# A change to a kernel

A Trainium2 kernel in Tile for eight cores. Each change is traced through the code before it is run; then its result is given, and at the end why.

## The inputs

From the reference program:

~~~python
D_MODEL = 1024
BATCH = 1
SEQ = 512
DEPTH = 2
SSD_HEADS = 16
SSD_HEAD_DIM = 64
SSD_INNER = SSD_HEADS * SSD_HEAD_DIM
SSD_GROUPS = 2
SSD_STATE = 128
SSD_CONV = 4
SSD_CHUNK = 128
SSD_CONV_CH = SSD_INNER + 2 * SSD_GROUPS * SSD_STATE
SB_HEADS = 16
SB_HEAD_DIM = 64
SB_INNER = SB_HEADS * SB_HEAD_DIM
SB_BLOCK = 128
HY_SPLITS = [SSD_INNER, SSD_INNER + SSD_CONV_CH, SSD_INNER + SSD_CONV_CH + SSD_HEADS,
             SSD_INNER + SSD_CONV_CH + SSD_HEADS + SB_INNER,
             SSD_INNER + SSD_CONV_CH + SSD_HEADS + 2 * SB_INNER]
HY_IN_COLS = SSD_INNER + SSD_CONV_CH + SSD_HEADS + 3 * SB_INNER
HY_MIX = SSD_INNER + SB_INNER
ML_HEADS = 8
ML_QK_DIM = 64
ML_V_DIM = 128
ML_QK = ML_HEADS * ML_QK_DIM
ML_V = ML_HEADS * ML_V_DIM
ML_CHUNK = 128
ML_GATE_CAP = 15.0
ML_SPLITS = [ML_QK, 2 * ML_QK, 2 * ML_QK + ML_V, 2 * ML_QK + 2 * ML_V,
             2 * ML_QK + 2 * ML_V + ML_HEADS]
ML_IN_COLS = 2 * ML_QK + 2 * ML_V + 2 * ML_HEADS
D_FF = 2816
~~~

The reference program's inputs, by name, type and shape, before any split over the cores:

~~~text
x: bfloat16 [1, 512, 1024]
norm_w: bfloat16 [2, 2, 1024]
hy_in_w: bfloat16 [1, 1024, 5648]
ssd_conv_w: bfloat16 [1, 4, 1536]
ssd_conv_b: bfloat16 [1, 1536]
ssd_dt_bias: bfloat16 [1, 16]
ssd_a_log: bfloat16 [1, 16]
ssd_d: bfloat16 [1, 16]
ssd_norm_w: bfloat16 [1, 1024]
sb_q_norm_w: bfloat16 [1, 64]
sb_k_norm_w: bfloat16 [1, 64]
hy_out_w: bfloat16 [1, 2048, 1024]
ml_in_w: bfloat16 [1, 1024, 3088]
ml_i_b: bfloat16 [1, 8]
ml_f_b: bfloat16 [1, 8]
ml_norm_w: bfloat16 [1, 1024]
ml_out_w: bfloat16 [1, 1024, 1024]
ffn_up_w: bfloat16 [2, 1024, 5632]
ffn_conv_w: bfloat16 [2, 3, 5632]
ffn_conv_b: bfloat16 [2, 5632]
ffn_down_w: bfloat16 [2, 2816, 1024]
~~~

## The kernel

This version passes the check below. Parts that the changes do not touch are left out, as marked.

~~~python
from concourse import mybir
import concourse.bass as bass
A = mybir.ActivationFunctionType
O = mybir.AluOpType
BF = mybir.dt.bfloat16
F32 = mybir.dt.float32
S8 = ("core_a", "core_b", "hbm")
NEG = -1e30
G8 = [list(range(8))]
UNITS = [[[(0, 0, 0, 256), (1, 256, 128, 128)]],
         [[(2, 0, 256, 256), (3, 256, 384, 128)], [(0, 0, 256, 256), (1, 256, 256, 256)]]]
AG = "R p f -> S p R f"
# ... lines 13 to 25 left out
def kernel(tc, ins, outs):
    nc = tc.nc
    V, P, T, SP, G = nc.vector, nc.scalar, nc.tensor, nc.sync, nc.gpsimd
    out = outs[0]
    x = ins["x"][0]
    def after(later, earlier, cls=mybir.DependencyClass.NoSync):
        tc.add_manual_dep(later.ins, earlier.ins.name, mybir.DependencyInfo(cls, mybir.DependencyReason.DATA), reason="order")
    with tc.sbuf_pool(name="cst", bufs=1) as cst, tc.sbuf_pool(name="wts", bufs=1) as wts, \
# ... lines 34 to 37 left out
        def wf():
            return wfp.tile([128, 512], F32, name="wf", tag="wf")
# ... lines 40 to 44 left out
        for H in range(2):
# ... lines 46 to 53 left out
        P.dma_start(out=pr0[0:8, :], in_=nw[0].rearrange("(k c) -> k c", k=8))
# ... lines 55 to 57 left out
        def wload(name, off, n, src, dst=None):
# ... lines 59 to 74 left out
        xown = big.tile([128, 4, 128], BF, name="xown")
# ... lines 76 to 80 left out
        def load_ffn(l):
            if l == 0:
                u = wts.tile([128, 8, 2, 352], BF, name=f"wup{l}")
            else:
                u = hyt[:].rearrange("p i f -> p (i f)")[:, 0:5632].rearrange("p (k g c) -> p k g c", k=8, g=2)
            src = ins["ffn_up_w"][l].rearrange("(k p) c -> p k c", p=128)
            r = []
            for gv in range(2):
                r.append(SP.dma_start(out=u[:, :, gv, :], in_=src[:, :, bass.ds(pid * 352 + 2816 * gv, 352)]))
            d = wts.tile([128, 8, 3, 128], BF, name=f"wdn{l}")
            ds_ = ins["ffn_down_w"][l].rearrange("(r q) c -> q r c", q=352)
            for j in range(3):
                n = 128 if j < 2 else 96
                r.append(SP.dma_start(out=d[0:n, :, j, :], in_=ds_[j * 128:j * 128 + n, :, :]))
            return u, d, r
        def load_ml():
# ... lines 97 to 99 left out
            r.append(wload("", pid * 128 + 1024, 128, mlw, dst=wvg[:, :, 0:128])[1])
            r.append(wload("", pid + 3072, 1, mlw, dst=wvg[:, :, 128:129])[1])
            r.append(wload("", pid + 3080, 1, mlw, dst=wvg[:, :, 129:130])[1])
            wqk = wts.tile([128, 8, 128], BF, name="wqk")
            r.append(wload("", pid * 64, 64, mlw, dst=wqk[:, :, 0:64])[1])
            r.append(wload("", pid * 64 + 512, 64, mlw, dst=wqk[:, :, 64:128])[1])
            wo, d = wload("wo", pid * 128 + 2048, 128, mlw)
            r.append(d)
            wml = wts.tile([128, 8, 128], BF, name="wml")
            r.append(SP.dma_start(out=wml[:], in_=ins["ml_out_w"][0].rearrange("(k p) c -> p k c", p=128)))
            return wvg, wqk, wo, wml, r
        def const(name, fill, dt, sel=None):
            c = cst.tile([128, 128], dt, name=name)
            G.memset(c[:], fill)
            if sel:
                pat, cm, op, f = sel
                G.affine_select(out=c[:], in_=c[:], pattern=[[pat, 128]], compare_op=op, fill=f, base=0, channel_multiplier=cm)
# ... lines 117 to 119 left out
        blk = cst.tile([128, 128], BF, name="blk")
        G.memset(blk[:], 0.0)
        G.memset(blk[0:64, 0:64], 1.0)
        G.memset(blk[64:128, 64:128], 1.0)
        eps = cst.tile([128, 1], F32, name="eps")
        G.memset(eps[:], 1e-6)
        mhalf = cst.tile([128, 2], F32, name="mhalf")
        G.memset(mhalf[:], -0.5)
        cw, cb = ins["ssd_conv_w"][0], ins["ssd_conv_b"]
        g4 = pida // 4
        P.dma_start(out=prc[0:4, 1:3, :], in_=cw[:, 1024:1536].rearrange("t (n g c) -> t n g c", n=2, g=2)[:, :, bass.ds(g4, 1), :].rearrange("t n o c -> t n (o c)"))
        P.dma_start(out=prc[4:5, 1:3, :], in_=cb[:, 1024:1536].rearrange("t (n g c) -> t n g c", n=2, g=2)[:, :, bass.ds(g4, 1), :].rearrange("t n o c -> t n (o c)"))
        P.dma_start(out=prc[0:4, 0, :], in_=cw[:, bass.ds(pida * 128, 128)])
        P.dma_start(out=prc[4:5, 0, :], in_=cb[:, bass.ds(pida * 128, 128)])
        for i, nm in ((0, "sb_q_norm_w"), (1, "sb_k_norm_w")):
            G.dma_start(out=pr1[i:i + 1, :].rearrange("o (h c) -> o h c", h=2), in_=ins[nm][0:1, :].unsqueeze(1).to_broadcast([1, 2, 64]))
        for i, nm in ((0, "ssd_dt_bias"), (2, "ssd_a_log"), (4, "ssd_d"), (6, "ml_i_b"), (7, "ml_f_b")):
            G.dma_start(out=hrow[:, i:i + (2 if i < 6 else 1)], in_=ins[nm][0:1, :])
        pidg = G.partition_id()
        G.dma_start(out=pr3[0:1, :], in_=ins["ssd_norm_w"][:, :])
        G.dma_start(out=pr3[1:2, :], in_=ins["ml_norm_w"][:, :])
        G.dma_start(out=pr3[2:6, :], in_=nw[:, bass.ds(pidg * 128, 128)])
        fcw, fcb = ins["ffn_conv_w"], ins["ffn_conv_b"]
        for l in range(2):
            G.dma_start(out=prf[0:6, l, :], in_=fcw[l].rearrange("t (g c) -> (t g) c", g=2)[:, bass.ds(pidg * 352, 352)])
            G.dma_start(out=prf[6:8, l, :], in_=fcb[l].rearrange("(g c) -> g c", g=2)[:, bass.ds(pidg * 352, 352)])
# ... lines 146 to 152 left out
        def params(rows, n, nm, w=128, behind=None):
            p = ps(BF, (128, 64))
            i = T.transpose(p[0:w, 0:n], rows, ident[0:n, 0:n])
            if behind is not None:
                after(i, behind)
            r = cst.tile([128, n], F32, name=nm)
# ... lines 159 to 161 left out
        def ex(name):
            return [big.tile([128, 8, 256], BF, name=f"{name}{H}") for H in range(2)]
        eSB, eSSD, eHa, eHb = ex("eSB"), ex("eSSD"), ex("eHa"), ex("eHb")
        dgt = big.tile([128, 9, 128], BF, name="dgt")
        xnb = big.tile([128, 32, 128], BF, name="xnb")
        xnT = xnb[:].rearrange("p i n -> p (i n)").rearrange("p (k f) -> p k f", k=8)
        eH = [eHa, eHb, eHa]
        eSt = [big.tile([8, 4, 256], BF, name=f"eSt{H}") for H in range(2)]
        eY = eSB
        shared = [*eSB, *eSSD, *eHa, *eHb, *eSt] + [eG[j][H] for j in range(3) for H in range(2)]
        for H in range(2):
            ss = wk.tile([128, 2], F32, name="ss")
            P.activation(eG[0][H][:].rearrange("p r f -> p (r f)")[:, 0:1024], xt[H][:, 0, :], A.Square, accum_out=ss[:, 0:1])
            V.scalar_tensor_tensor(out=eG[1][H][:].rearrange("p r f -> p (r f)")[:, 0:1024], in0=xt[H][:, 1, :], scalar=1.0, in1=xt[H][:, 1, :], op0=O.mult, op1=O.mult, accum_out=ss[:, 1:2])
            for tt in range(2):
                t = 2 * H + tt
                l1 = wk.tile([128, 1], F32, name="l1")
                P.activation(l1[:], ss[:, tt:tt + 1], A.Ln, scale=1.0 / 1024, bias=eps[:])
                rs = wk.tile([128, 1], F32, name="rs1")
                P.activation(rs[:], l1[:], A.Exp, scale=-0.5)
                xn = eHa[H][:].rearrange("p r f -> p (r f)")[:, tt * 1024:(tt + 1) * 1024]
                V.tensor_scalar(out=xn, in0=xt[H][:, tt, :], scalar1=rs[:], scalar2=None, op0=O.mult)
# ... lines 184 to 186 left out
                V.tensor_tensor(out=xnT[:, 0:5, t * 128:(t + 1) * 128], in0=p[:, 0:5, :],
                                in1=prm0[:, 0:5].unsqueeze(2).to_broadcast([128, 5, 128]), op=O.mult)
                for k in range(5, 8):
                    P.activation(xnT[:, k, t * 128:(t + 1) * 128], p[:, k, :], A.Copy, scale=prm0[:, k:k + 1])
        with tc.manual_schedule(engines={mybir.EngineType.PE, mybir.EngineType.Activation, mybir.EngineType.DVE}), \
                tc.collective(replica_groups=G8, shared_outs=[e[:] for e in shared], sems=36) as cc:
            sems = list(cc.sems)
            def bcast(dst, src, pat=AG):
# ... lines 195 to 203 stand in the diff
                P.activation(row[:], p[0:1, 0:256], A.Copy)
                bcast(eSt[H][:, slot, :], row[:], "R p f -> S (R p) f")
            def rstd(H, slot):
                p = ps()
                T.matmul(p[:, 0:256], ones[0:8, :], eSt[H][:, slot, :], start=True, stop=True)
                for tt in range(2):
                    T.matmul(p[:, 256 + tt:257 + tt], eSt[H][:, slot, tt * 128:(tt + 1) * 128], ones[0:8, 0:1], start=True, stop=True)
                r = wk.tile([128, 258], F32, name="rsf", bufs=2)
                P.activation(r[:], p[:, 0:258], A.Ln, scale=1.0 / 1024, bias=eps[:])
                P.activation(r[:], r[:], A.Exp, scale=-0.5)
                return r[:, 256:258], r[:, 0:256]
            def rstd_pool(H, slot):
                p = ps()
                for tt in range(2):
                    T.matmul(p[:, tt:tt + 1], eSt[H][:, slot, tt * 128:(tt + 1) * 128], ones[0:8, 0:1], start=True, stop=True)
                ms = wk.tile([128, 2], F32, name="ms", bufs=4)
                V.tensor_scalar(out=ms[:], in0=p[:, 0:2], scalar1=1.0 / 1024, scalar2=1e-6, op0=O.mult, op1=O.add)
                rc = wk.tile([128, 2], F32, name="rc", bufs=4)
                G.tensor_tensor(out=rc[:], in0=ms[:], in1=mhalf[:], op=O.pow)
                d = wk.tile([128, 2, 128], BF, name="rsd")
                for tt in range(2):
                    V.tensor_scalar(out=d[:, tt, :], in0=ident[:], scalar1=rc[:, tt:tt + 1], scalar2=None, op0=O.mult)
                return d
            def rstd_pool_row(d):
                p2 = ps()
                T.matmul(p2[:, 0:256], ones[:], d[:].rearrange("p t n -> p (t n)"), start=True, stop=True)
                rs = wk.tile([128, 256], BF, name="rs", bufs=2)
                P.activation(rs[:], p2[:, 0:256], A.Copy)
                return rs[:]
            def rsqrt(ap, scale, dt):
                ln = wf()
                P.activation(ln[:], ap, A.Ln, scale=scale, bias=eps[:])
                rs = wf() if dt == F32 else wb()
                i = P.activation(rs[:], ln[:], A.Exp, scale=-0.5)
# ... lines 238 to 240 left out
            qws = cst.tile([128, 1], F32, name="qws")
            V.tensor_scalar(out=qws[:], in0=prm[:, 0:1], scalar1=0.125, scalar2=None, op0=O.mult)
            diags = big.tile([128, 12, 128], BF, name="diags")
            for i in (4, 5, 6, 7, 8, 9, 10, 11, 0, 1, 2, 3):
                V.tensor_scalar(out=diags[:, i, :], in0=ident[:], scalar1=pconv[i // 4][:, i % 4:i % 4 + 1], scalar2=None, op0=O.mult)
# ... lines 246 to 253 left out
            hbf = cst.tile([128, 8], F32, name="hbf")
            aneg = cst.tile([128, 2], F32, name="aneg")
            dcol = cst.tile([128, 1], F32, name="dcol")
            v = big.tile([128, 4, 128], BF, name="v")
            dtr = wk.tile([128, 4, 2], F32, name="dtr")
            def qk_sq(p):
                sq = wb()
                P.activation(sq[:], p[:], A.Square)
                return sq
            def qk_norm(p, sq, col, nm):
                p2 = ps()
                T.matmul(p2[:], blk[:], sq[:], start=True, stop=True)
                rs, i = rsqrt(p2[:], 1.0 / 64, F32)
                o = big.tile([128, 512], BF, name=nm)
                V.scalar_tensor_tensor(out=o[:], in0=p[:], scalar=col, in1=rs[:], op0=O.mult, op1=O.mult)
                return o, i
            def v_half(hf):
# ... lines 271 to 276 left out
                V.tensor_tensor(out=dtr[:, 2 * hf:2 * hf + 2, :], in0=p[:, :, 128:130],
                                in1=hbf[:, 0:2].unsqueeze(1).to_broadcast([128, 2, 2]), op=O.add)
# ... lines 279 to 288 left out
            i_an = P.activation(aneg[:], hbf[:, 2:4], A.Exp)
            V.tensor_scalar(out=aneg[:], in0=aneg[:], scalar1=-1.0, scalar2=None, op0=O.mult)
            v_half(0)
            kT, last_nle = qk_norm(pk, sq_k, prm[:, 1:2], "kT")
            after(last_nle, i_an)
            v_half(1)
            def conv_in(w):
                p = projT(w)
                u = wk.tile([128, 515], BF, name="u")
# ... lines 298 to 300 left out
            def conv_mm(i, u):
                p2 = ps()
                for tap in range(4):
                    T.matmul(p2[:], diags[:, 4 * i + tap, :], u[:, tap:tap + 512], start=(tap == 0), stop=(tap == 3))
                return p2
            def ffn_params(l, eng):
                prmf[l] = [params(prf[:, l, j * 128:j * 128 + (128 if j < 2 else 96)], 8, f"prmf{l}{j}", 128 if j < 2 else 96) for j in range(3)]
                dgf[l] = dgt if l == 0 else xnb[:, 0:9, :]
                for j in range(3):
                    n = 128 if j < 2 else 96
                    for i in range(3):
                        eng.tensor_scalar(out=dgf[l][0:n, i * 3 + j, 0:n], in0=ident[0:n, 0:n], scalar1=prmf[l][j][0:n, 2 * i:2 * i + 1], scalar2=None, op0=O.mult)
            prmf, dgf = {}, {}
            conv = {}
            uB = conv_in(wB)
            dt_ = wk.tile([128, 4, 2], F32, name="dt_")
            sp_ins = [P.activation(dt_[:], dtr[:], A.Softplus)]
            after(sp_ins[0], last_nle)
            da = wk.tile([128, 4, 2], F32, name="da")
            V.tensor_tensor(out=da[:], in0=dt_[:], in1=aneg[:].unsqueeze(1).to_broadcast([128, 4, 2]), op=O.mult)
            pre = wk.tile([128, 4, 2], F32, name="pre")
            V.memset(pre[:, 0, :], 0.0)
            for t in range(1, 4):
                V.tensor_tensor(out=pre[:, t, :], in0=pre[:, t - 1, :], in1=da[:, t - 1, :], op=O.add)
            def cum(zp, unit, sps, fresh):
                first = fresh
                for i, off, t0, n in unit:
                    T.matmul(zp[:, off:off + n], Lneg[:], sps[i][0], start=first, stop=False, skip_group_check=True)
                    first = False
# ... lines 330 to 376 left out
            def sb_mm(H, h, ysb, ws):
                hs = slice(64 * h, 64 * h + 64)
                first = True
                for unit, w in ws:
                    for i, off, t0, n in reversed(unit):
                        c0 = t0 - 256 * H
                        T.matmul(ysb[hs, c0:c0 + n], v[:, i, hs], w[:, off:off + n], start=first, stop=True, skip_group_check=True)
                        first = False
# ... lines 385 to 390 left out
            def dt_cum():
# ... lines 392 to 395 left out
                V.tensor_scalar(out=nA[:], in0=Acol[:], scalar1=-1.0, scalar2=None, op0=O.mult)
            def dec_diag(H):
                d = wf()[:].rearrange("p (h t n) -> p h t n", h=2, t=2)
                G.tensor_tensor(out=d[:], in0=identf[:].unsqueeze(1).unsqueeze(1).to_broadcast([128, 2, 2, 128]),
                                in1=Acol[:, :, 2 * H:2 * H + 2].unsqueeze(3).to_broadcast([128, 2, 2, 128]), op=O.mult)
# ... lines 401 to 409 left out
            def dec_exp(H, row, rm, order):
                res = []
                for unit in UNITS[H]:
                    pair = []
                    for h in range(2):
                        dc = wf()
                        for i, off, t0, n in unit:
                            c0 = h * 256 + t0 - 256 * H
                            o = off
                            if t0 == i * 128:
                                last = P.activation(dc[:, off:off + 128], rm[:, c0:c0 + 128], A.Exp, bias=nA[:, h, i:i + 1])
                                for e in order:
                                    after(last, e)
                                c0, o, n = c0 + 128, off + 128, n - 128
                            if n > 0:
                                last = P.activation(dc[:, o:o + n], row[:, c0:c0 + n], A.Exp, bias=nA[:, h, i:i + 1])
                                for e in order:
                                    after(last, e)
                        pair.append(dc)
                    res.append(pair)
# ... lines 430 to 435 left out
            def ssd_m(H, ui, p, dec):
                N = sum(u[3] for u in UNITS[H][ui])
                ms = []
                for h in range(2):
                    m = wb()
                    V.tensor_tensor(out=m[:, 0:N], in0=p[:, 0:N], in1=dec[ui][h][:, 0:N], op=O.mult)
                    ms.append(m)
                return ms
            def ssd_mm(H, ui, yss, ms):
                for h in range(2):
                    hs = slice(64 * h, 64 * h + 64)
                    for idx, (i, off, t0, n) in enumerate(UNITS[H][ui]):
                        c0 = t0 - 256 * H
                        T.matmul(yss[hs, c0:c0 + n], xdt[:, i, hs], ms[h][:, off:off + n], start=(ui == 0 and idx == 0), stop=True, skip_group_check=True)
            def ssd_send(H, yss):
                cs = slice(256 * H, 256 * H + 256)
                yv = wf()
                V.scalar_tensor_tensor(out=yv[:, 0:256], in0=xsT[:, cs], scalar=dcol[:], in1=yss[:, 0:256], op0=O.mult, op1=O.add)
                V.tensor_tensor(out=yv[:, 0:256], in0=yv[:, 0:256], in1=zs[:, cs], op=O.mult)
                yb = big.tile([128, 256], BF, name=f"yssb{H}")
                V.tensor_scalar(out=yb[:], in0=yv[:, 0:256], scalar1=pc(0), scalar2=None, op0=O.mult)
# ... lines 457 to 491 left out
            ffn_params(0, V)
# ... lines 493 to 497 left out
            for i, nm in ((1, "BT"), (2, "CT"), (0, "xsT")):
                o = big.tile([128, 512], BF, name=nm)
                silu.append((o, P.activation(o[:], conv[i][:], A.Silu, bias=pconv[i][:, 4:5])))
            BT, CT, xsT = [o for o, _ in silu]
            zs = big.tile([128, 512], BF, name="zs")
            P.activation(zs[:], pz[:], A.Silu)
            P.preload_act_table_set("natural_log_exp_and_others")
# ... lines 505 to 509 left out
            xdt = big.tile([128, 4, 128], BF, name="xdt")
            V.tensor_tensor(out=xdt[:].rearrange("p t (h d) -> p t h d", h=2), in0=xp[:].rearrange("p t (h d) -> p t h d", h=2),
                            in1=dt_[:].unsqueeze(3).to_broadcast([128, 4, 2, 64]), op=O.mult)
# ... lines 513 to 515 left out
            ssd_mm(0, 0, yss, msA)
            yvA = ssd_send(0, yss)
            msB = ssd_m(1, 0, cbB, decB)
            msB1 = ssd_m(1, 1, cbB1, decB)
# ... lines 520 to 530 stand in the diff
                    T.matmul(pB[:, tt * 128:(tt + 1) * 128], xown[:, 2 * H + tt, :], ident[:], start=(tt == 0), stop=False, skip_group_check=True)
                for r in range(8):
                    T.matmul(pB[:, 0:256], why[:, 8 + r, :], eSB[H][:, r, :], start=False, stop=(r == 7), skip_group_check=True)
                return pB
            def out0_A(H, pB):
# ... lines 536 to 538 left out
                _, rs = rstd(H, 0)
                h = big.tile([128, 256], F32, name=f"hres{H}")
                tmp = wf()
                V.tensor_tensor(out=tmp[:, 0:256], in0=pA[:, 0:256], in1=rs, op=O.mult)
                V.tensor_tensor(out=h[:], in0=pB[:, 0:256], in1=tmp[:, 0:256], op=O.add)
                send_h(H, 0, 1, h, 3)
                return h
# ... lines 546 to 552 stand in the diff
                def rstd(s):
                    _, s.rs = rstd(s.H, s.slot)
                def rstd_p1(s):
                    s.d = rstd_pool(s.H, s.slot)
                def rstd_p2(s):
                    s.rs = rstd_pool_row(s.d)
                def up(s, j):
                    H, l = s.H, s.l
                    n = 128 if j < 2 else 96
                    p = ps(F32, (128, 2, 256))
# ... lines 563 to 569 stand in the diff
                    n = 128 if j < 2 else 96
                    u, pm = uf[j], prmf[l][j]
                    c = ps()
# ... lines 573 to 585 stand in the diff
                        s.pd = ps()
# ... lines 587 to 617 stand in the diff
                return h
            vx = big.tile([128, 4, 132], BF, name="vx")
            G.memset(vx[:, :, 128:129], 1.0)
            zeros = cst.tile([128, 256], F32, name="zeros")
            G.memset(zeros[:], 0.0)
# ... lines 623 to 636 stand in the diff
                    s.ts = slice(2 * H, 2 * H + 2)
                def rstd(s):
                    s.rc, s.rs = rstd(s.H, s.slot)
                def proj(s):
                    H, e, rc = s.H, s.e, s.rc
                    s.pv = p = ps(F32, (128, 2, 256))
                    for tt in range(2):
                        for k in range(8):
                            T.matmul(p[:, tt, 0:130], e[:, k, tt * 128:(tt + 1) * 128], wvg[:, k, :], start=(k == 0), stop=(k == 7))
                    s.gt = gt = wk.tile([128, 2, 2], F32, name="gt")
                    for tt in range(2):
                        V.scalar_tensor_tensor(out=gt[:, tt, :], in0=p[:, tt, 128:130], scalar=rc[:, tt:tt + 1], in1=hbf[:, 6:8], op0=O.mult, op1=O.add)
                    for tt in range(2):
                        s.first = P.activation(vx[:, 2 * H + tt, 0:128], p[:, tt, 0:128], A.Copy, scale=rc[:, tt:tt + 1])
                def gates(s):
                    gt = s.gt
                    V.tensor_scalar(out=gt[:], in0=gt[:], scalar1=500.0, scalar2=None, op0=O.min)
                    mact(gt[:], gt[:], A.Exp, scale=2.0 / 15.0)
                    V.tensor_scalar(out=gt[:], in0=gt[:], scalar1=1.0, scalar2=None, op0=O.add)
                    V.reciprocal(gt[:], gt[:])
                    s.cap = cap = wk.tile([128, 2, 2], F32, name="cap")
                    V.tensor_scalar(out=cap[:], in0=gt[:], scalar1=-30.0, scalar2=15.0, op0=O.mult, op1=O.add)
                    s.lf = lf = wk.tile([128, 2], F32, name="lf")
                    mact(lf[:], cap[:, :, 1], A.Exp, scale=-1.0)
                    mact(lf[:], lf[:], A.Ln, bias=1.0)
                def qko(s):
                    H, e = s.H, s.e
                    p = ps()
                    for k in range(8):
                        T.matmul(p[:, 0:256], wqk[:, k, :], e[:, k, :], start=(k == 0), stop=(k == 7))
# ... lines 667 to 679 stand in the diff
                    mact(g_, g_, A.Exp, scale=-1.0)
                def c1(s):
                    H, lf, ts = s.H, s.lf, s.ts
                    pre = wk.tile([128, 3], F32, name="prel")
                    if H == 0:
                        V.memset(pre[:, 0:1], 0.0)
                    else:
                        V.tensor_copy(pre[:, 0:1], carry["sum"])
                    for tt in range(2):
                        V.tensor_tensor(out=pre[:, tt + 1:tt + 2], in0=pre[:, tt:tt + 1], in1=lf[:, tt:tt + 1], op=O.add)
                    carry["sum"] = pre[:, 2:3]
                    pb = ps()
                    T.matmul(pb[:, 0:2], U[:], lf[:], start=True, stop=False)
                    T.matmul(pb[:, 0:2], onesf[:], pre[:, 0:2], start=False, stop=True)
                    s.nB = nB = wk.tile([128, 2], F32, name="nB")
                    V.tensor_copy(nB[:], pb[:, 0:2])
                    V.tensor_tensor(out=ucol[:, ts], in0=s.cap[:, :, 0], in1=nB[:], op=O.add)
# ... lines 697 to 702 stand in the diff
                    H = s.H
                    s.Mrow = Mrow = big.tile([128, 256], F32, name=f"Mrow{H}")
                    V.tensor_tensor_scan(out=Mrow[:], data0=s.ur[:, 0:256], data1=zeros[:], initial=(0.0 if H == 0 else carry["M"]), op0=O.max, op1=O.max)
                    carry["M"] = Mrow[:, 255:256]
                    md = wf()[:, 0:256].rearrange("p (t n) -> p t n", t=2)
                    V.tensor_tensor(out=md, in0=Mrow[:].rearrange("p (t n) -> p t n", t=2),
                                    in1=maskA[:].unsqueeze(1).to_broadcast([128, 2, 128]), op=O.subtract)
# ... lines 710 to 715 stand in the diff
                        for i, off, t0, n in unit:
                            c0 = t0 - 256 * H
                            o = off
                            if t0 == i * 128:
                                mact(dc[:, off:off + 128], md[:, c0 // 128, :], A.Exp, scale=-1.0, bias=ucol[:, i:i + 1])
                                c0, o, n = c0 + 128, off + 128, n - 128
# ... lines 722 to 729 stand in the diff
                    s.sws = {}
                    for ui, unit in enumerate(UNITS[H]):
                        N = sum(u[3] for u in unit)
                        p = ps()
                        for i, off, t0, n in unit:
                            c0 = t0 - 256 * H
                            T.matmul(p[:, off:off + n], mk[:, i * 128:(i + 1) * 128], s.mq[:, c0:c0 + n], start=True, stop=True)
                        m = wb()
                        V.tensor_tensor(out=m[:, 0:N], in0=p[:, 0:N], in1=s.decs[ui][:, 0:N], op=O.mult)
                        for i, off, t0, n in unit:
                            s.sws[i] = (m, off, t0)
                def nm(s):
                    H = s.H
                    num = ps(F32, (128, 2, 256))
                    for tt in range(2):
                        t = 2 * H + tt
                        for i in range(t + 1):
                            m, off, t0 = s.sws[i]
                            c = off + t * 128 - t0
                            T.matmul(num[:, tt, 0:129], m[:, c:c + 128], vx[:, i, 0:129], start=(i == 0), stop=(i == t))
                    ssn = wk.tile([128, 2], F32, name="ssn")
                    den = wk.tile([128, 2], F32, name="den")
                    mact(den[:], num[:, :, 128], A.Abs)
                    for tt in range(2):
                        jk = wk.tile([128, 128], BF, name="jk")
                        mact(jk[:], num[:, tt, 0:128], A.Square, accum_out=ssn[:, tt:tt + 1])
                    V.tensor_tensor(out=den[:], in0=den[:], in1=s.emt[:], op=O.max)
                    V.reciprocal(den[:], den[:])
# ... lines 758 to 765 stand in the diff
                def tr(s):
                    p = ps(BF, (128, 256))
                    for tt in range(2):
                        T.transpose(p[:, tt * 128:(tt + 1) * 128], s.hm[:, tt, :], ident[:])
                    ym = big.tile([128, 256], BF, name=f"ym{s.H}")
                    V.scalar_tensor_tensor(out=ym[:], in0=p[:], scalar=pc(1), in1=s.og[:, 0:256], op0=O.mult, op1=O.mult)
                    bcast(eY[s.H][:], ym[:])
            def out1(H):
                p = ps()
# ... lines 775 to 781 stand in the diff
            pBA = out0_B(0)
            stats(0, 0, yvA)
            yss = ps()
            ssd_mm(1, 0, yss, msB)
            ssd_mm(1, 1, yss, msB1)
            yvB = ssd_send(1, yss)
            pBB = out0_B(1)
            stats(1, 0, yvB)
            h0[0] = out0_A(0, pBA)
# ... lines 791 to 829 stand in the diff
                for tt in range(2):
                    T.transpose(p[:, tt * 128:(tt + 1) * 128], h3[:, tt * 128:(tt + 1) * 128], ident[:])
                ob = big.tile([128, 2, 128], BF, name=f"ob{H}")
                V.tensor_copy(ob[:].rearrange("p t c -> p (t c)"), p[:])
                dst = eO[H][:].rearrange("p r f -> p (r f)").rearrange("p (t r c) -> p t r c", t=2, r=8)
# ... lines 835 to 838 stand in the diff
~~~

## The check

Each version is built for the chip and then run in the instruction-level simulator with its race detector on. The run must end, and the outputs must be finite and agree with the reference within bounds. A version can fail by a data race, a semaphore race, a deadlock, NaN or inf, wrong values, a read of memory that it has not written, or a refusal by the build. The simulator fills memory that was never written with NaN and refuses most reads of bytes that still belong to an earlier tile. Tile gives a tile its slot at its first write; tiles of one tag take their slots in the order in which the code first writes them, while other ready work may be reordered; a deadlock over slots is found when the kernel is built.

## Change 1, to the kernel above

~~~diff
--- before.py
+++ after.py
@@ -195,9 +195,13 @@
                 s = sems.pop(0)
                 cc.remote_dma_broadcast_einops(dst, src, remote_sem=s, repeat=pat)
                 cc.wait_inc(s, 16, acquire=[dst])
-            def stats(H, slot, src):
+            def stats_sq(src):
                 sq = wb()
                 P.activation(sq[:, 0:256], src, A.Square)
+                return sq
+            def stats(H, slot, src):
+                stats_row(H, slot, stats_sq(src))
+            def stats_row(H, slot, sq):
                 p = ps()
                 T.matmul(p[0:1, 0:256], ones[:, 0:1], sq[:, 0:256], start=True, stop=True)
                 row = wk.tile([1, 256], BF, name="row")
@@ -520,11 +524,13 @@
             wup0, wdn0, ffn0_loads = load_ffn(0)
             wvg, wqk, wo, wml, ml_loads = load_ml()
             wup, wdn = [wup0], [wdn0]
-            def send_h(H, idx, slot, h, ncol):
+            def send_h1(H, idx, h, ncol):
                 hb_ = wb()
                 V.tensor_scalar(out=hb_[:, 0:256], in0=h[:], scalar1=pc(ncol), scalar2=None, op0=O.mult)
                 bcast(eH[idx][H][:], hb_[:, 0:256])
-                stats(H, slot, h[:])
+                return stats_sq(h[:])
+            def send_h(H, idx, slot, h, ncol):
+                stats_row(H, slot, send_h1(H, idx, h, ncol))
             def out0_B(H):
                 pB = ps()
                 for tt in range(2):
@@ -546,7 +552,7 @@
             uf = [big.tile([128, 2, 514], BF, name=f"uf{j}") for j in range(3)]
             for j in range(3):
                 V.memset(uf[j][:, :, 0:2], 0.0)
-            last_silu = [None]
+            prmh = []
             class Ffn:
                 def __init__(s, H, l, idx, slot):
                     s.H, s.l, s.e, s.slot, s.p, s.pd = H, l, eH[idx][H], slot, {}, None
@@ -563,7 +569,12 @@
                     for gv in range(2):
                         for k in range(8):
                             T.matmul(p[0:n, gv, :], wup[l][:, k, gv, j * 128:j * 128 + n], s.e[:, k, :], start=(k == 0), stop=(k == 7))
-                    u = uf[j]
+                    s.p[j] = p
+                    if l == 0:
+                        s.ev(j)
+                def ev(s, j):
+                    H, u, p = s.H, uf[j], s.p[j]
+                    n = 128 if j < 2 else 96
                     V.tensor_tensor(out=u[0:n, :, 2 + 256 * H:258 + 256 * H], in0=p[0:n], in1=s.rs[0:n, :].unsqueeze(1).to_broadcast([n, 2, 256]), op=O.mult)
                 def cv(s, j):
                     H, l = s.H, s.l
@@ -573,13 +584,19 @@
                     for tap in range(3):
                         T.matmul(c[0:n, 0:256], dgf[l][0:n, tap * 3 + j, 0:n], u[0:n, 0, 256 * H + tap:256 * H + tap + 256], start=(tap == 0), stop=(tap == 2))
                     vv = wf()[0:n, 0:256]
-                    V.tensor_scalar(out=vv, in0=u[0:n, 1, 256 * H:256 * H + 256], scalar1=pm[0:n, 1:2], scalar2=pm[0:n, 7:8], op0=O.mult, op1=O.add)
+                    pv = pm if l == 0 else prmh[j]
+                    P.activation(vv, u[0:n, 1, 256 * H:256 * H + 256], A.Identity, scale=pv[0:n, 1:2], bias=pv[0:n, 7:8])
                     for tap in (1, 2):
-                        V.scalar_tensor_tensor(out=vv, in0=u[0:n, 1, 256 * H + tap:256 * H + tap + 256], scalar=pm[0:n, 2 * tap + 1:2 * tap + 2], in1=vv, op0=O.mult, op1=O.add)
-                    sg = wf()
-                    last_silu[0] = P.activation(sg[0:n, 0:256], c[0:n, 0:256], A.Silu, bias=pm[0:n, 6:7])
+                        V.scalar_tensor_tensor(out=vv, in0=u[0:n, 1, 256 * H + tap:256 * H + tap + 256], scalar=pv[0:n, 2 * tap + 1:2 * tap + 2], in1=vv, op0=O.mult, op1=O.add)
+                    sg = wf()[0:n, 0:256]
                     gb = wb()
-                    V.tensor_tensor(out=gb[0:n, 0:256], in0=vv, in1=sg[0:n, 0:256], op=O.mult)
+                    if l == 0:
+                        P.activation(sg, c[0:n, 0:256], A.Silu, bias=pm[0:n, 6:7])
+                        V.tensor_tensor(out=gb[0:n, 0:256], in0=vv, in1=sg, op=O.mult)
+                    else:
+                        P.activation(sg, c[0:n, 0:256], A.Tanh, scale=0.5, bias=pv[0:n, 6:7])
+                        V.scalar_tensor_tensor(out=vv, in0=c[0:n, 0:256], scalar=pm[0:n, 6:7], in1=vv, op0=O.add, op1=O.mult)
+                        V.scalar_tensor_tensor(out=gb[0:n, 0:256], in0=sg, scalar=1.0, in1=vv, op0=O.add, op1=O.mult)
                     bcast(eG[j][H][0:n], gb[0:n, 0:256])
                 def down(s, j):
                     if s.pd is None:
@@ -587,31 +604,6 @@
                     n = 128 if j < 2 else 96
                     for r in range(8):
                         T.matmul(s.pd[:, 0:256], wdn[s.l][0:n, r, j, :], eG[j][s.H][0:n, r, :], start=(j == 0 and r == 0), stop=(j == 2 and r == 7))
-            def ffn(l, idx, slot, fin, mid=None):
-                a, b = Ffn(0, l, idx, slot), Ffn(1, l, idx, slot)
-                a.rstd()
-                a.up(0)
-                a.up(1)
-                a.cv(0)
-                a.up(2)
-                b.rstd_p1()
-                a.cv(1)
-                b.rstd_p2()
-                b.up(0)
-                a.cv(2)
-                b.up(1)
-                b.cv(0)
-                b.up(2)
-                b.cv(1)
-                a.down(0)
-                a.down(1)
-                b.cv(2)
-                a.down(2)
-                fin(0, a.pd)
-                b.down(0)
-                b.down(1)
-                b.down(2)
-                fin(1, b.pd)
             def add_res(H, p, old, nm, dt=F32):
                 h = big.tile([128, 256], dt, name=f"{nm}{H}")
                 V.tensor_tensor(out=h[:], in0=p[:, 0:256], in1=old[:], op=O.add)
@@ -623,14 +615,7 @@
             mk = big.tile([64, 512], BF, name="mk")
             ucol = big.tile([128, 4], F32, name="ucol")
             carry = {}
-            ml_act = [None]
-            def mact(*a, **k):
-                i = P.activation(*a, **k)
-                if ml_act[0] is not None:
-                    after(i, ml_act[0])
-                ml_last[0] = i
-                return i
-            ml_last = [None]
+            mact = P.activation
             class Ml:
                 def __init__(s, H, slot):
                     s.H, s.slot, s.e = H, slot, eH[1][H]
@@ -667,13 +652,19 @@
                     s.mq = mq = wk.tile([64, 256], BF, name="mq")
                     V.scalar_tensor_tensor(out=mq[:], in0=p[0:64, 0:256], scalar=0.125, in1=s.rs[0:64, :], op0=O.mult, op1=O.mult)
                     V.tensor_tensor(out=mk[:, 256 * H:256 * H + 256], in0=p[64:128, 0:256], in1=s.rs[64:128, :], op=O.mult)
+                def ol(s):
+                    H, e = s.H, s.e
                     po = ps()
                     for k in range(8):
                         T.matmul(po[:, 0:256], wo[:, k, :], e[:, k, :], start=(k == 0), stop=(k == 7))
-                    s.og = wf()
+                    s.og = big.tile([128, 256], F32, name=f"og{H}")
                     V.tensor_tensor(out=s.og[:, 0:256], in0=po[:, 0:256], in1=s.rs, op=O.mult)
                 def ogate(s):
                     g_ = s.og[:, 0:256]
+                    if s.H == 1:
+                        mact(g_, g_, A.Tanh, scale=0.5)
+                        V.tensor_scalar(out=g_, in0=g_, scalar1=1.0, scalar2=0.5, op0=O.add, op1=O.mult)
+                        return
                     mact(g_, g_, A.Exp, scale=-1.0)
                     V.tensor_scalar(out=g_, in0=g_, scalar1=1e18, scalar2=None, op0=O.min)
                     mact(g_, g_, A.Ln, bias=1.0)
@@ -697,6 +688,9 @@
                     d = wf()[:, 0:256].rearrange("p (t n) -> p t n", t=2)
                     V.tensor_tensor(out=d, in0=identf[:].unsqueeze(1).to_broadcast([128, 2, 128]),
                                     in1=ucol[:, ts].unsqueeze(2).to_broadcast([128, 2, 128]), op=O.mult)
+                    s.ud = d
+                def c1b(s):
+                    d = s.ud
                     s.ur = ps()
                     T.matmul(s.ur[:, 0:256], onesf[:], d.rearrange("p t n -> p (t n)"), start=True, stop=True)
                 def c2(s):
@@ -710,6 +704,11 @@
                     pm = ps()
                     for tt in range(2):
                         T.matmul(pm[:, tt:tt + 1], Mrow[0:1, tt * 128:(tt + 1) * 128], onesf[0:1, 0:1], start=True, stop=True)
+                    s.emt = emt = wk.tile([128, 2], F32, name="emt")
+                    V.tensor_tensor(out=emt[:], in0=s.nB[:], in1=pm[:, 0:2], op=O.subtract)
+                    s.md = md
+                def c2b(s):
+                    H, md, Mrow, emt = s.H, s.md, s.Mrow, s.emt
                     s.decs = []
                     for unit in UNITS[H]:
                         dc = wf()
@@ -722,8 +721,6 @@
                             if n > 0:
                                 mact(dc[:, o:o + n], Mrow[:, c0:c0 + n], A.Exp, scale=-1.0, bias=ucol[:, i:i + 1])
                         s.decs.append(dc)
-                    s.emt = emt = wk.tile([128, 2], F32, name="emt")
-                    V.tensor_tensor(out=emt[:], in0=s.nB[:], in1=pm[:, 0:2], op=O.subtract)
                     mact(emt[:], emt[:], A.Exp)
                 def sc(s):
                     H = s.H
@@ -758,8 +755,12 @@
                     r2 = wk.tile([128, 2], F32, name="r2")
                     V.tensor_tensor(out=r2[:], in0=den[:], in1=den[:], op=O.mult)
                     V.tensor_tensor(out=r2[:], in0=r2[:], in1=ssn[:], op=O.mult)
-                    mact(r2[:], r2[:], A.Ln, scale=1.0 / 128, bias=eps[:])
-                    mact(r2[:], r2[:], A.Exp, scale=-0.5)
+                    if H == 0:
+                        mact(r2[:], r2[:], A.Ln, scale=1.0 / 128, bias=eps[:])
+                        mact(r2[:], r2[:], A.Exp, scale=-0.5)
+                    else:
+                        V.tensor_scalar(out=r2[:], in0=r2[:], scalar1=1.0 / 128, scalar2=1e-6, op0=O.mult, op1=O.add)
+                        G.tensor_tensor(out=r2[:], in0=r2[:], in1=mhalf[:], op=O.pow)
                     V.tensor_tensor(out=r2[:], in0=r2[:], in1=den[:], op=O.mult)
                     s.hm = hm = wk.tile([128, 2, 128], BF, name="hm")
                     V.tensor_tensor(out=hm[:], in0=num[:, :, 0:128], in1=r2[:].unsqueeze(2).to_broadcast([128, 2, 128]), op=O.mult)
@@ -775,7 +776,7 @@
                 for r in range(8):
                     T.matmul(p[:, 0:256], wml[:, r, :], eY[H][:, r, :], start=(r == 0), stop=(r == 7))
                 h2[H] = add_res(H, p, h1[H], "h2")
-                send_h(H, 2, 3, h2[H], 5)
+                return send_h1(H, 2, h2[H], 5)
             o4 = out[0].rearrange("(t p) c -> p t c", p=128)
             eO = eSSD
             h0, h1, h2 = {}, {}, {}
@@ -791,39 +792,7 @@
             h0[1] = out0_A(1, pBB)
             def fin0(H, p):
                 h1[H] = add_res(H, p, h0[H], "h1")
-                send_h(H, 1, 2, h1[H], 4)
-            ffn(0, 0, 1, fin0)
-            ml_act[0] = P.preload_act_table_set("natural_log_exp_and_others")
-            after(ml_act[0], last_silu[0])
-            a, b = Ml(0, 2), Ml(1, 2)
-            a.rstd()
-            a.proj()
-            wup1, wdn1, ffn1_loads = load_ffn(1)
-            for d in ffn1_loads:
-                after(d, a.first, mybir.DependencyClass.Sync)
-            wup.append(wup1)
-            wdn.append(wdn1)
-            a.gates()
-            a.qko()
-            a.c1()
-            b.rstd()
-            b.proj()
-            a.c2()
-            b.gates()
-            a.sc()
-            b.qko()
-            b.c1()
-            a.ogate()
-            a.nm()
-            b.c2()
-            a.tr()
-            b.sc()
-            b.ogate()
-            b.nm()
-            out1(0)
-            b.tr()
-            ffn_params(1, V)
-            out1(1)
+                return send_h1(H, 1, h1[H], 4)
             def fin1(H, p):
                 h3 = add_res(H, p, h2[H], "h3", BF)
                 p = ps(BF, (128, 256))
@@ -835,4 +804,104 @@
                 bcast(dst, ob[:], "R p t c -> S p t R c")
                 for tt in range(2):
                     (SP if tt == 0 else P).dma_start(out=o4[:, 2 * H + tt, :], in_=dst[:, tt, :, :].rearrange("p r c -> p (r c)"))
-            ffn(1, 2, 3, fin1)
+            a, b = Ffn(0, 0, 0, 1), Ffn(1, 0, 0, 1)
+            ma, mb = Ml(0, 2), Ml(1, 2)
+            a.rstd()
+            a.up(0)
+            a.up(1)
+            a.cv(0)
+            a.up(2)
+            b.rstd_p1()
+            a.cv(1)
+            b.rstd_p2()
+            b.up(0)
+            a.cv(2)
+            b.up(1)
+            b.cv(0)
+            a.down(0)
+            a.down(1)
+            b.up(2)
+            b.cv(1)
+            a.down(2)
+            sq = fin0(0, a.pd)
+            b.cv(2)
+            P.preload_act_table_set("natural_log_exp_and_others")
+            b.down(0)
+            stats_row(0, 2, sq)
+            ma.rstd()
+            ma.proj()
+            wup1, wdn1, ffn1_loads = load_ffn(1)
+            for d in ffn1_loads:
+                after(d, ma.first, mybir.DependencyClass.Sync)
+            wup.append(wup1)
+            wdn.append(wdn1)
+            ma.qko()
+            ma.gates()
+            b.down(1)
+            ma.c1()
+            b.down(2)
+            ma.c1b()
+            sq = fin0(1, b.pd)
+            ma.ol()
+            ma.c2()
+            stats_row(1, 2, sq)
+            ma.c2b()
+            ma.ogate()
+            ma.sc()
+            ma.nm()
+            mb.rstd()
+            mb.proj()
+            ma.tr()
+            mb.qko()
+            mb.gates()
+            P.preload_act_table_set("exp_and_others")
+            ffn_params(1, V)
+            for j in range(3):
+                r = cst.tile([128, 8], F32, name=f"prmh{j}")
+                n = 128 if j < 2 else 96
+                V.tensor_scalar(out=r[0:n], in0=prmf[1][j][0:n], scalar1=0.5, scalar2=None, op0=O.mult)
+                prmh.append(r)
+            mb.c1()
+            mb.ol()
+            mb.c1b()
+            sq = out1(0)
+            mb.c2()
+            stats_row(0, 3, sq)
+            mb.c2b()
+            mb.ogate()
+            mb.sc()
+            a, b = Ffn(0, 1, 2, 3), Ffn(1, 1, 2, 3)
+            mb.nm()
+            a.rstd_p1()
+            a.up(0)
+            mb.tr()
+            a.rstd_p2()
+            a.up(1)
+            a.ev(0)
+            a.cv(0)
+            a.up(2)
+            a.ev(1)
+            a.cv(1)
+            sq = out1(1)
+            a.ev(2)
+            a.cv(2)
+            stats_row(1, 3, sq)
+            a.down(0)
+            b.rstd_p1()
+            a.down(1)
+            b.rstd_p2()
+            a.down(2)
+            b.up(0)
+            b.ev(0)
+            fin1(0, a.pd)
+            b.up(1)
+            b.ev(1)
+            b.cv(0)
+            b.up(2)
+            b.ev(2)
+            b.cv(1)
+            b.down(0)
+            b.cv(2)
+            b.down(1)
+            b.down(2)
+            fin1(1, b.pd)
~~~

### Trace

1. Hunks, in order.
   - `stats` splits into `stats_sq` (tag of `wb`) and `stats_row` (one `ps` tile, `row`, one semaphore).
   - `send_h1` returns the square; `send_h` keeps the old pair.
   - `last_silu` goes, and the list `prmh` comes.
   - `Ffn.up` stores `s.p[j]`; `ev` does the scaled evacuation into `uf[j]`.
   - `cv`: the first value tap moves to ScalarE `Identity`; layer 1 uses `Tanh` and halved parameters.
   - `ffn()` is removed; `mact` loses its `after` edge.
   - `qko` splits off `ol`; `og` moves from `wf()` to `big`, 1024 B per half.
   - `ogate` for H=1 uses `Tanh`.
   - `c1`/`c1b` and `c2`/`c2b` split, keeping `s.ud`, `s.md`, `s.emt` between calls.
   - `nm` for H=1 uses a GpSimd `pow`.
   - `out1` and `fin0` return the square; the tail is one explicit interleaving.

2. Statistics. Does each read of `eSt` follow its broadcast? `stats_row(0, 2, sq)` precedes `ma.rstd()`, `stats_row(1, 2, sq)` precedes `mb.rstd()`, `stats_row(0, 3, sq)` precedes layer 1's `a.rstd_p1()`, and `stats_row(1, 3, sq)` precedes its `b.rstd_p1()`. The reassigned `sq` is consumed each time before the next assignment. Every send still pops one semaphore, and the number of sends is unchanged: two per `fin0` and `out1`, one per `cv`, `tr` and `fin1`. The 36 therefore serve as before.

3. Layer-1 arithmetic. `prmh[j]` is 0.5 times all eight columns, rows 0:n. With z = c + b6, `Tanh` receives 0.5·c + 0.5·b6 = z/2. `vv` holds half the value convolution, since columns 1, 3, 5 and bias 7 are halved. Then `vv` = z·val/2 using the unhalved `pm[0:n, 6:7]`, and `gb` = (tanh(z/2)+1)·z·val/2, which is silu(z)·val. For j=2, n is 96 in both the `prmh` write and the reads. `prmh` is filled after `ffn_params(1, V)` and before the first layer-1 `cv`; layer 0 picks `pm`. Values agree.

4. Operands. `scalar_tensor_tensor` with in0 `c` (PSUM) and in1 `vv` (SBUF) has one PSUM tensor, which the Trainium skill's PSUM page requires of VectorE. The new `pow` reads `r2` and `mhalf`, both `[128, 2]` fp32 in SBUF, so GpSimd meets no PSUM. `emt` subtracts one PSUM column pair from SBUF `nB`. The new two-SBUF-input VectorE forms start at partition 0 on both sides. All legal.

5. `uf` contents. Layer 1: `a.ev(0)` writes columns 2:258 before `a.cv(0)` reads 0:258. The middle trip is `a.up(2)`, `a.ev(1)`, `a.cv(1)`. Last, `b.ev(2)` writes 258:514, and `b.cv(2)` reads 256:514, whose first two columns came from `a.ev(2)`. Does `a.ev(0)` overwrite something layer 0 still reads? `b.cv(0)` of layer 0 stands far earlier on PE and DVE, and these accesses are tracked. No missing write appears.

6. Activation tables. The removed `after` edges held `mact` behind the preload. The block names `Activation` in `manual_schedule`, so the code's order now does that. The last `Ln` is in `mb.gates()`, before `P.preload_act_table_set("exp_and_others")`. After it come `Square`, `Copy`, `Exp`, `Tanh`, `Abs`, `Identity`; the skill's ScalarE page puts exp, tanh and the cheap fillers there. H=1's `nm` avoids `Ln`, and layer 1 uses `rstd_p1` for both halves. The H=1 gate, (tanh(x/2)+1)·0.5, equals the sigmoid.

7. PSUM slots. Could a tile wait for a release that stands later on an in-order queue? Around `b.down(0)`, `b.pd` stays open while `ma.rstd`, `ma.proj`, `ma.qko`, `ma.c1` take one tile each, freed within the call. At `ma.c1b` only `s.ur` joins `b.pd`, which `fin0(1, b.pd)` then frees; `ol` and `c2` follow with `ur`, `po`, `pm`. In layer 1, `s.p[0]` stays across `mb.tr` and `rstd_pool_row`; `a.up(1)` adds a second before `a.ev(0)` frees the first; `p[2]` stays over `out1(1)`, then `a.ev(2)`. Three or four tiles at most are live in code order. The pool's size is left out; the printed opening of the sequence `pBA`, `yss`, `pBB`, plus the `pA`/`rstd` tiles of `out0_A`, already needs about that many.

8. SBUF tags. `wb`: a pending `sq` adds one tile across `b.cv(2)` or `a.cv(2)`, whereas `msB` and `msB1` already kept four beside `stats(0, 0, yvA)`. `wf`: `ud` lives from `c1` to `c1b`; `md` plus two `decs` is three, and `og` no longer occupies one. `rsf` has two slots: `ma`'s rows end at `ma.ol()`, before `mb.rstd()`. `mq`, `cap`, `lf`, `emt`, `nB` of `ma` end before `mb`'s begin; `hm` of `ma` ends at `ma.tr()`, before `mb.nm()`. No cycle found.

9. Remote overwrites. `out1(0)` broadcasts into `eHa[0]` on all cores. Might a peer still read it in layer 0's `a.up`? The sender needs `eY[0]` from every peer, and each peer sends that from `ma.tr`, after its own `a.up` on PE; the TensorE page states that matmuls complete in program order. For `eHa[1]` the same chain runs through `mb.tr`. Layer 1's `eG[j][0]` writes need `eHa[0]` from all peers, each past `a.down(2)`; `eG[j][1]` needs `out1(1)` from all, past `b.down(2)`. `eSB` is rewritten by `tr` after `eHb` from every peer, which follows `out0_B`. Ordered by data in each case.

10. Earlier weight load. `load_ffn(1)` writes `hyt` while `b.down(1)` of layer 0 is pending. That matmul reads `wdn0`, a separate tile `wdn0`, and `b.up(2)` reads `wup0`, also separate. Sync edges to `ma.first` remain. `ffn_params(1, V)` writes `xnb`, whose readers are tracked.

11. Waits on queues. `fin1(0, a.pd)` puts an output DMA on ScalarE that waits for all peers' `eO[0]`; `b.cv` activations queue behind it. Each peer's `fin1(0)` depends only on earlier work, so this delays without closing a circle.

12. Weighing. `og0`, `og1` add 2048 B and `prmh` 96 B per partition; the total cannot be formed from the printed lines, and this is a residual risk beside the pool sizes. The riskiest access is the overwrite of `eHa[0]` after layer 0, closed by `bcast(eY[s.H][:], ym[:])` standing behind the peers' `up` matmuls. The forecast is a pass.

Verdict before the run: it passes the check (chance of passing: 80 in 100).

### Result

The version passed the check.

## Why change 1 passed

A near version read memory that it had not written, or went out of bounds:

~~~text
concourse.bass_interp.WorkerFailure: Worker process crashed during simulation: 1 (exit code 1), 3 (exit code 1), 4 (exit code 1), 5 (exit code 1), 6 (exit code 1), 7 (exit code 1), 8 (exit code 1)
Worker 1 raised RuntimeError: Attempt to read data for sbuf tensor prmf12_1389 (id: 220) accessed memory that's partially uninitialized
(The other workers' errors are in this exception's `raised`, and on stderr.)
~~~

From that version to this one:

~~~diff
--- before.py
+++ after.py
@@ -859,5 +859,6 @@
             for j in range(3):
                 r = cst.tile([128, 8], F32, name=f"prmh{j}")
-                V.tensor_scalar(out=r[:], in0=prmf[1][j][:], scalar1=0.5, scalar2=None, op0=O.mult)
+                n = 128 if j < 2 else 96
+                V.tensor_scalar(out=r[0:n], in0=prmf[1][j][0:n], scalar1=0.5, scalar2=None, op0=O.mult)
                 prmh.append(r)
             mb.c1()
~~~

The halved parameters are where the near version broke. `ffn_params` builds the third layer-1 tile with `128 if j < 2 else 96`, and `params` transposes into `p[0:w, 0:n]`, while the tile `r` is declared `[128, n]`. So for j=2 the transpose yields 96 rows of a 128-row tile; the copy out of PSUM is left out, and the message shows that not all of the tile is written.

The near version read `prmf[1][j][:]`, all 128 rows. The simulator stopped on `prmf12_1389`, "partially uninitialized": the name `prmf{l}{j}` with l=1, j=2. In this version `n = 128 if j < 2 else 96` with `in0=prmf[1][j][0:n]` keeps the read inside the 96 rows, and `out=r[0:n]` writes just those.

The unwritten rows 96 to 127 of `prmh2` are never read, because `cv` takes `pv[0:n, ...]` with the same n. Order holds too: `ffn_params(1, V)` and the `prmh` loop stand before the first layer-1 `cv`, and layer 0 takes `pm`. The rule, no read of unwritten bytes, comes from the check and the message.

The other risks (table switch, slots, remote overwrites) were put to the build and the simulator run alone; no chip run is printed.

The trace in hindsight. The forecast was right. Step 3 decided the point of the near failure: "For j=2, n is 96 in both the `prmh` write and the reads". It bounded the new tile's write and reads, though it did not spell out that the source `prmf12` has only 96 usable rows; the copy in `params` is left out.

Recounted: 2048 B for `og0` and `og1`, 96 B for `prmh`, columns 258:514 and 256:514 for the last `ev` and `cv`.

Step 7 rested on an unprinted PSUM pool size, step 8 on unprinted `wb` and `wf` depths, and step 12 on an unformed space total. The pass settles those three doubts for the build and the simulator; behaviour on a chip is not run.

To carry over. When a change derives a new tile from per-block parameter tiles whose last block fills fewer partitions than declared, check that the derivation reads and writes only those rows and that every later read uses the same bound.
